# A change to a kernel

A Trainium2 kernel in Tile. Each change is traced through the code before it is run; then its result is given, and at the end why.

## The inputs

From the reference program:

~~~python
D_MODEL = 2048
BATCH = 1
SEQ = 256
DEPTH = 1
HEAD_DIM = 128
N_Q_HEADS = 8
N_KV_HEADS = 2
GQA_GROUP = N_Q_HEADS // N_KV_HEADS
ATTN_WIDTH = N_Q_HEADS * HEAD_DIM
KV_WIDTH = N_KV_HEADS * HEAD_DIM
WINDOW = 128
BLOCK = 128
SPAN = BLOCK + 2 * WINDOW
N_BUCKETS = 32
MAX_DISTANCE = 128
POOL_SIZES = (2, 4, 8, 16)
N_POOL_GROUPS = len(POOL_SIZES)
POOL_WIDTH = D_MODEL // 2
POOL_GROUP_WIDTH = POOL_WIDTH // N_POOL_GROUPS
SPLIT_WIDTHS = (ATTN_WIDTH, KV_WIDTH, KV_WIDTH, ATTN_WIDTH, POOL_WIDTH, POOL_WIDTH)
SPLIT_POINTS = tuple(int(s) for s in np.cumsum(SPLIT_WIDTHS)[:-1])
IN_WIDTH = int(sum(SPLIT_WIDTHS))
N_BRANCHES = 2
EPS = 1e-6
NEG_INF = -1e30
HEAD_DIM_A = 64
HQ_A = 16
HKV_A = 4
GQA_GROUP_2 = HQ_A // HKV_A
ROPE_THETA = 10000.0
H_B = 4
DK_B = D_MODEL // 2 // H_B
DV_B = D_MODEL // H_B
GK_RANK = 16
GK_NORMALIZER = 16.0
CHUNK = 64
D_FF = ((8 * D_MODEL // 3 + 255) // 256) * 256
CONV_WIDTH = 3
Q_A = HQ_A * HEAD_DIM_A
KV_A = HKV_A * HEAD_DIM_A
def setup_inputs(seed=0):
    out = dict(first_inputs(seed))
    for name, value in second_inputs(seed + 1).items():
        if name != "x":
            out[name + "_2"] = value
    return out
def setup_inputs(seed=0):
    import zlib
    import numpy as np
    out = dict(_drawn_inputs(seed))
    spreads = {}
    factors = {'rel_bias_table': 8.0,
     'pre_norm_g': 8.0,
     'post_norm_g': 8.0,
     'attn_sink': 8.0,
     'pool_scale': 8.0,
     'w_branch_attn': 4.642,
     'b_merge': 8.0,
     'mix_norm_pre_2': 5.105,
     'mix_norm_post_2': 8.0,
     'attn_sinks_2': 64.0,
     'b_gk_2': 4.331,
     'gla_norm_2': 8.0,
     'ffn_norm_pre_2': 21.434,
     'ffn_norm_post_2': 34.958,
     'conv_b_2': 21.545}
    for name, (base, spread) in spreads.items():
        noise = np.random.default_rng([zlib.crc32(name.encode()), seed]).standard_normal(out[name].shape)
        drawn = base * np.exp(spread * noise) if base else spread * noise
        out[name] = jnp.asarray(drawn.astype(out[name].dtype))
    for name, factor in factors.items():
        out[name] = (out[name] * factor).astype(out[name].dtype)
    return out
~~~

## The kernel

This version passes the check below. Parts that the changes do not touch are left out, as marked.

~~~python
import math
from collections import deque
from contextlib import ExitStack
import numpy as np
import concourse.bass as bass
import concourse.tile as tile
from concourse import mybir
F32 = mybir.dt.float32
F32R = mybir.dt.float32r
I32 = mybir.dt.int32
AF = mybir.ActivationFunctionType
ALU = mybir.AluOpType
AX = mybir.AxisListType
PSUM = bass.MemoryType.PSUM
DRAM = bass.MemoryType.DRAM
P = 128
S = 256
D = 2048
NCH = D // P
EPS = 1e-6
NEG = -1e30
DFF = 5632
POOL_SIZES = (2, 4, 8, 16)
MAGIC = 12582912.0
TWO_PI = 2.0 * math.pi
SLOTS = 47
LOOK = 4
DEPTH = {"start": 10, "one": 6, "two": 6, "ffn": 6, "down": 8}
GROUPS1 = ((0, 2), (2, 2), (4, 4), (8, 4), (12, 4))
GROUPS2 = ((0, 4), (4, 4), (8, 4), (12, 4))
NB2 = 11
VB2 = (7, 8, 9, 10)
ORDER2 = VB2 + (0, 1, 2, 3, 4, 5, 6)
NM = 0
NATIVE1 = (0.4, 0.4, 0.4, 0.4, 0.2)
NATIVE2 = (0.0, 0.0, 0.0, 0.0)
R_START = 0.6
R_ONE = 0.38
R_TWO = 0.6
R_DOWN = 0.5
LATENCY = 0.2
SLACK = -0.7
WIDTH = 4
RATE1 = 1
RATE2 = 2
TABLES = {AF.Exp: 0, AF.Sigmoid: 2, AF.Sqrt: 3, AF.Ln: 5, AF.Silu: 18, AF.Sin: 18}
def _buckets():
    rel = np.arange(-255, 257)
    n = np.abs(rel)
    large = np.zeros(512, np.int64)
    for i, v in enumerate(n):
        e = 8
        for j, edge in enumerate((8, 12, 16, 23, 32, 46, 64, 91)):
            if v >= edge:
                e = 8 + j
        large[i] = e
    return np.where(rel > 0, 16, 0) + np.where(n < 8, n, large), n
# ... lines 58 to 97 left out
    def __init__(self, b, eng, key):
        self.b, self.eng, self.key = b, eng, key
    def __getattr__(self, op):
        f = getattr(self.eng, op)
        def call(*a, **k):
            self.b.charge(self.key, op, a, k)
            return f(*a, **k)
        return call
class Machine:
    def __init__(self, b, nc):
        self.tensor = Clocked(b, nc.tensor, "pe")
        self.scalar = Clocked(b, nc.scalar, "act")
        self.vector = Clocked(b, nc.vector, "dve")
        self.gpsimd, self.sync = nc.gpsimd, nc.sync
class Task:
    def __init__(self, gen, ready):
        self.gen, self.ready, self.tick = gen, ready, 0
class Builder:
    def __init__(self, tc, es, I, out, dbg=None):
        self.tc, self.nc, self.I, self.out = tc, Machine(self, tc.nc), I, out
# ... lines 118 to 121 left out
        pool = lambda *a, **k: es.enter_context(tc.tile_pool(*a, **k))
# ... lines 123 to 131 left out
        self.tick = 0
        self.rate = RATE1
        self.ev = deque()
        self.drained = 0
        self.width = WIDTH
        self.order = []
        self.gq = deque()
        self.gacc = 0.0
        self.nacc = 0.0
        self.raws = {}
        self.h32 = [None] * 16
        self.n_dma = 0
        self.n_ent = 0
        self.halves = deque()
        self.n_split = 0
        self.look = LOOK
        self.depth = 6
        self.n_used = 0
    def nm(self, s):
        self.uid += 1
        return f"{s}{self.uid}"
    def act(self, dt=F32):
        return self.actp.tile([P, 4, S], dt, name=self.nm("a"), tag="act")
    def flat(self, t):
        return t.rearrange("p a b -> p (a b)")
    def s1(self):
        return self.s1p.tile([P, S], F32, name=self.nm("s"), tag="s1")
    def col(self):
        return self.colp.tile([P, 16], F32, name=self.nm("c"), tag="col")
    def mm(self):
        return self.mmp.tile([P, 4, S], F32, name=self.nm("mm"), tag="mm")
    def ms(self):
        return self.msp.tile([P, 512], F32, name=self.nm("ms"), tag="ms")
    def const(self, shape, dt=F32, name="k"):
        n = self.nm(name)
        return self.cst.tile(shape, dt, name=n, tag=n)
    def charge(self, key, op, a, k):
# ... lines 169 to 172 left out
        if key == "pe":
            rate = 2 if op == "transpose" else (1 if a[2].dtype == F32R else 4)
            cost = n * rate / 2400.0 + 0.0025
        elif key == "act":
            cost = 0.24 + n / 1200.0
            if op == "activation" and a[2] in TABLES and self.table != TABLES[a[2]]:
                self.table = TABLES[a[2]]
                cost += 1.28
        else:
            src = a[1] if len(a) > 1 and hasattr(a[1], "shape") else out
            m = 1
            for d in src.shape[1:]:
                m *= d
            cost = 0.065 + max(m, n) / 960.0
        clk = self.clk
        t = max(clk[key], clk["pe"] - 4.0, self.cur.ready if self.cur else 0.0)
        clk[key] = t + cost
        if self.cur:
            self.cur.ready = t + cost + LATENCY
    def run_piece(self, task):
        old, self.cur = self.cur, task
        try:
            return next(task.gen)
        except StopIteration:
            return False
        finally:
            self.cur = old
    def add_ev(self, gen):
        self.ev.append(Task(gen, self.clk["pe"]))
    def step(self):
        while self.ev:
            if self.run_piece(self.ev[0]) is not False:
                break
            self.ev.popleft()
        self.step_bg()
    def flush(self):
        while self.ev:
            t = self.ev.popleft()
            while self.run_piece(t) is not False:
                pass
    def step_bg(self):
# ... lines 214 to 226 left out
        return n
    def add_bg(self, gen, front=False):
        t = Task(gen, max(self.clk.values()) if front else self.clk["pe"])
        if front:
            self.bg.insert(0, t)
        else:
            self.bg.append(t)
    def drain(self, done=None):
        while self.bg and not (done and done()):
            self.drained += 1
            assert self.drained < 3000
            if not self.step_bg() and self.bg:
                self.clk["pe"] = max(self.clk["pe"], min(t.ready for t in self.bg[:self.width]) - SLACK)
    def plan_w(self, w, k0, c0, n=512, nk=4, ratio=0.0, native=0.0):
        for k in range(k0, k0 + nk, 2):
            ap = w[k * P:min(k + 2, k0 + nk) * P, c0:c0 + n].rearrange("(k p) c -> p k c", p=P)
            self.nacc += native
            whole = self.nacc >= 1.0
            self.nacc -= whole
            self.order.append(("n" if whole else "w", ap, (w.tensor.name, k, c0), n))
            self.gacc += ratio
            while self.gacc >= 1.0 and self.gq:
                self.gacc -= 1.0
                self.order.append(self.gq.popleft())
# ... lines 251 to 264 left out
    def issue(self):
        while self.n_dma < len(self.order) and self.n_dma < self.n_ent + self.depth:
            ent = self.order[self.n_dma]
            raw = self.flat(self.act())
            o = 0
            for ap in (ent[1] if ent[0] == "g" else [ent[1]]):
                a, b = ap.shape[1:]
                self.nc.sync.dma_start(raw[:, o:o + a * b].rearrange("p (a b) -> p a b", b=b), ap)
                o += a * b
            self.raws[self.n_dma] = raw
            self.n_dma += 1
    def advance(self):
        nc = self.nc
        ent = self.order[self.n_ent]
        raw = self.raws.pop(self.n_ent)
        if ent[0] == "w":
            n = ent[3]
            m = n * ent[1].shape[1]
            raw = raw[:, :m]
            hi, lo = self.flat(self.act(F32R))[:, :m], self.flat(self.act(F32R))[:, :m]
            nc.scalar.copy(hi, raw)
            nc.vector.tensor_tensor(lo, raw, hi, op=ALU.subtract)
            self.halves.append((ent[2], hi.rearrange("p (k c) -> p k c", c=n), lo.rearrange("p (k c) -> p k c", c=n)))
            self.n_split += 1
        elif ent[0] == "n":
            self.halves.append((ent[2], raw[:, :ent[3] * ent[1].shape[1]].rearrange("p (k c) -> p k c", c=ent[3]), None))
            self.n_split += 1
        else:
            _, _, j, k0 = ent
            w = j["width"]
            nk = 1024 // w
            if j["acc"] is None:
                j["acc"] = self.act()
            for k in range(nk):
                acc = self.flat(j["acc"])[:, k * w:(k + 1) * w]
                src = raw[:, k * w:(k + 1) * w]
                cc = self.cs[j["which"]][:, k0 + k:k0 + k + 1]
                if k0 == 0:
                    nc.vector.tensor_scalar(acc, src, cc, None, op0=ALU.mult)
                else:
                    nc.vector.scalar_tensor_tensor(acc, src, cc, acc, op0=ALU.mult, op1=ALU.add)
            if k0 + nk == NCH:
                a = self.flat(j["acc"])
                for k in range(1, nk):
                    nc.vector.tensor_tensor(a[:, :w], a[:, :w], a[:, k * w:(k + 1) * w], op=ALU.add)
                self.add_bg(self.finish(j), True)
        self.n_ent += 1
        self.issue()
    def finish(self, j):
        nc = self.nc
        acc = self.flat(j["acc"])
        yield
        q = 0
        for n, fin in j["runs"]:
            for i0 in range(0, n, 4):
                m = min(4, n - i0)
                ps = self.ms()
                for i in range(m):
# ... lines 323 to 328 left out
                self.mod_fin(fin, i0, red[:, :m])
        j["done"] = True
    def mod_fin(self, fin, i0, red):
        nc = self.nc
# ... lines 333 to 341 left out
        nc.vector.tensor_tensor(red, red, b, op=ALU.add)
        if kind == "scale":
            nc.vector.scalar_tensor_tensor(o, red, 1.0, ex, op0=ALU.add, op1=ALU.mult)
        else:
            nc.vector.tensor_tensor(o, red, ex, op=ALU.mult)
    def phase(self, name):
        self.depth = DEPTH[name]
        self.issue()
    def pump(self, upto):
        while self.n_split < upto and self.n_ent < len(self.order):
            self.advance()
    def half(self, w, k, c0):
        self.pump(self.n_used + self.look)
        key, hi, lo = self.halves.popleft()
        assert key == (w.tensor.name, k, c0), (key, w.tensor.name, k, c0)
        self.n_used += 1
        return hi, lo
    def mmul(self, out, lhsT, rhs, start, stop):
        self.nc.tensor.matmul(out, lhsT, rhs, start=start, stop=stop, skip_group_check=True)
    def have(self, xs, k):
        self.drain(lambda: xs[k] is not None)
        return xs[k]
    def blk_a(self, xs, w, c0, n, k0=0):
        acc = self.mm()
        for kc in range(n):
            if kc % 2 == 0:
                wh, wl = self.half(w, k0 + kc, c0)
            xh, xl = self.have(xs, k0 + kc)
            parts = ((wh, xh), (wh, xl), (wl, xh)) if wl else ((wh, self.h32[k0 + kc]),)
            for j in range(4):
                for p, (a, b) in enumerate(parts):
                    self.mmul(acc[:, j, :], a[:, kc % 2, j * P:(j + 1) * P], b,
                              kc == 0 and p == 0 and j % 2 == 0, kc == n - 1 and p == len(parts) - 1)
            self.step()
        return acc
    def blk_b(self, xs, w, c0, n, k0=0):
        acc = self.mm()
        av = acc.rearrange("p (t a) b -> p t (a b)", t=2)
        for kc in range(n):
            if kc % 2 == 0:
                wh, wl = self.half(w, k0 + kc, c0)
            xh, xl = self.have(xs, k0 + kc)
            parts = ((wh, xh), (wh, xl), (wl, xh)) if wl else ((wh, self.h32[k0 + kc]),)
            for t in range(2):
                for p, (b, a) in enumerate(parts):
                    self.mmul(av[:, t, :], a[:, t * P:(t + 1) * P], b[:, kc % 2, :],
                              kc == 0 and p == 0, kc == n - 1 and p == len(parts) - 1)
            self.step()
        return acc
    def blk_split(self, xs, w, c0, n, tail, after):
        acc = self.mm()
        av = acc.rearrange("p (t a) b -> p t (a b)", t=2)
        held, ahead = {}, 0
        for ts, ks in (((0, 1), range(n - tail)), ((0,), range(n - tail, n)), ((1,), range(n - tail, n))):
            for kc in ks:
                if ts[0] == 0 and kc % 2 == 0:
                    held[kc] = self.half(w, kc, c0)
                wh, wl = held[kc & -2]
                xh, xl = xs[kc]
                for t in ts:
                    for p, (b, a) in enumerate(((wh, xh), (wh, xl), (wl, xh))):
                        self.mmul(av[:, t, :], a[:, t * P:(t + 1) * P], b[:, kc % 2, :],
                                  kc == 0 and p == 0, kc == n - 1 and p == 2)
                self.step()
                if ts[0] and kc % 2:
                    del held[kc & -2]
                    ahead += 1
                    self.pump(self.n_used + self.look + ahead)
            if len(ts) == 1:
                after(ts[0], av[:, ts[0], :])
    def pairs_split(self, w, cols, n, parts):
        held = {}
        for t in range(2):
            self.drain(lambda: self.h_ok[t] > 0)
            for b in range(0, len(cols), 2):
                acc = self.mm()
                av = acc.rearrange("p (t a) b -> p t (a b)", t=2)
                for m in range(2):
                    for kc in range(n):
                        if t == 0 and kc % 2 == 0:
                            held[b + m, kc] = self.half(w, kc, cols[b + m])
                        wh, wl = held[b + m, kc & -2]
                        xh, xl = self.h_new[kc]
                        for p, (d, a) in enumerate(((wh, xh), (wh, xl), (wl, xh))):
                            self.mmul(av[:, m, :], a[:, t * P:(t + 1) * P], d[:, kc % 2, :],
                                      kc == 0 and p == 0, kc == n - 1 and p == 2)
                        self.step()
                for m in range(2):
                    if t == 0:
                        parts.append(self.act())
                    pv = parts[b + m].rearrange("p (t a) b -> p t (a b)", t=2)
                    self.nc.scalar.copy(pv[:, t, :], av[:, m, :])
    def blk_kv(self, xs, w, c0, n, k0=0):
        acc = self.mm()
        for kc in range(n):
            if kc % 2 == 0:
                wh, wl = self.half(w, k0 + kc, c0)
            xh, xl = self.have(xs, k0 + kc)
            parts = ((wh, xh), (wh, xl), (wl, xh)) if wl else ((wh, self.h32[k0 + kc]),)
            last = len(parts) - 1
            for j in range(2):
                for p, (a, b) in enumerate(parts):
                    self.mmul(acc[:, j, :], a[:, kc % 2, j * P:(j + 1) * P], b,
                              kc == 0 and p == 0 and j == 0, kc == n - 1 and p == last)
            for t in range(2):
                for p, (b, a) in enumerate(parts):
                    self.mmul(acc[:, 2 + t, :], a[:, t * P:(t + 1) * P], b[:, kc % 2, 256:512],
                              kc == 0 and p == 0 and t == 0, kc == n - 1 and p == last)
            self.step()
        return acc
    def split(self, src):
        hi, lo = self.act(F32R), self.act(F32R)
        self.nc.scalar.copy(hi, src)
        self.nc.vector.tensor_tensor(lo, src, hi, op=ALU.subtract)
        return hi, lo
    def split_to(self, xs, g, src):
        hi, lo = self.split(src)
        for c in range(4):
            xs[4 * g + c] = (hi[:, c, :], lo[:, c, :])
    def rsqrt(self, out, src, scale, n):
        for _ in self.gen_rsqrt(out, src, scale, n):
            pass
    def gen_rsqrt(self, out, src, scale, n):
        nc = self.nc
        new = self.col if n <= 16 else self.s1
        v, y, t = new(), new(), new()
        nc.vector.tensor_scalar(v[:, :n], src, scale, EPS, op0=ALU.mult, op1=ALU.add)
        nc.scalar.activation(t[:, :n], v[:, :n], AF.Sqrt)
        yield
        nc.vector.reciprocal(y[:, :n], t[:, :n])
        nc.vector.tensor_tensor(t[:, :n], y[:, :n], y[:, :n], op=ALU.mult)
        nc.vector.scalar_tensor_tensor(t[:, :n], t[:, :n], -0.5, v[:, :n], op0=ALU.mult, op1=ALU.mult)
        nc.vector.scalar_tensor_tensor(out, t[:, :n], 1.5, y[:, :n], op0=ALU.add, op1=ALU.mult)
    def bc(self, r, n=4):
        return r.unsqueeze(1).to_broadcast([P, n, S])
    def gen_h(self, xs, src, chunks, A, Sh, jobs=()):
        nc = self.nc
        while not all(self.jobs[j]["done"] for j in jobs) or any(src[j] is None for j in chunks):
            yield 0
        n = len(chunks)
        hf, hi, lo = self.act(), self.act(F32R), self.act(F32R)
        for c0 in range(0, n, 2):
            for c in range(c0, min(c0 + 2, n)):
                j = chunks[c]
                nc.scalar.activation(hf[:, c, :], src[j], AF.Identity, scale=A[:, j:j + 1], bias=Sh[:, j:j + 1])
            v = slice(c0, min(c0 + 2, n))
            nc.scalar.copy(hi[:, v, :], hf[:, v, :])
            nc.vector.tensor_tensor(lo[:, v, :], hf[:, v, :], hi[:, v, :], op=ALU.subtract)
            for c in range(c0, min(c0 + 2, n)):
                xs[chunks[c]] = (hi[:, c, :], lo[:, c, :])
                self.h32[chunks[c]] = hf[:, c, :]
    def load_rows(self, spec):
        nc = self.nc
        R = self.s1()
        nc.vector.memset(R[:, :P], 0.0)
        r0 = 0
        for name, ap, n in spec:
            nc.sync.dma_start(R[r0:r0 + n, :P], ap.rearrange("(n p) -> n p", p=P))
            r0 += n
        return R
    def take_cols(self, R, spec):
        nc = self.nc
        ps = self.ms()
        n = sum(s[2] for s in spec)
        nc.tensor.transpose(ps[:, :P], R[:, :P], self.ident)
        t = self.const([P, n], name="pc")
        nc.scalar.copy(t, ps[:, :n])
        r0 = 0
        for name, ap, k in spec:
            self.pc[name] = t[:, r0:r0 + k]
            r0 += k
        return t
    def gen_params(self):
        nc, I = self.nc, self.I
# ... lines 516 to 524 left out
        for r in rs:
            R = self.load_rows(r)
            yield 16
            self.take_cols(R, r)
    def gen_xn(self, a, r, dst, o, t):
        nc = self.nc
        nc.scalar.activation(a[:, o:o + 512], a[:, o:o + 512], AF.Copy, scale=r)
        yield
        ps = self.ms()
        for c in range(4):
            nc.tensor.transpose(ps[:, c * P:(c + 1) * P], a[:, o + c * P:o + (c + 1) * P], self.ident)
        yield
        nc.scalar.copy(dst[:, :, t * P:(t + 1) * P], ps.rearrange("p (a b) -> p a b", a=4))
    def setup(self):
        nc, I = self.nc, self.I
# ... lines 540 to 595 left out
        def rest():
            for g in range(1, 4):
                for t in range(2):
                    yield from self.gen_xn(xt[t][g // 2], rr[:, t:t + 1], xg[g], g % 2 * 512, t)
# ... lines 600 to 606 left out
    def gen_rope_tables(self):
        nc = self.nc
        pi = self.s1p.tile([P, S], I32, name=self.nm("pi"), tag="s1")
# ... lines 610 to 613 left out
        A, B, C, T = (w[:, i, :] for i in range(4))
        z = self.act()
        acc, U, V = z[:, 0, :], z[:, 1, :], z[:, 2, :]
        ts = lambda o, i, s, op, s2=None, op2=None: (
            e.tensor_scalar(o, i, s, None, op0=op) if s2 is None else e.tensor_scalar(o, i, s, s2, op0=op, op1=op2))
        def rnd(o, i, s):
            ts(o, i, s, ALU.mult, MAGIC, ALU.add)
            ts(o, o, MAGIC, ALU.subtract)
        def sub_mul(o, k, c, i):
            ts(V, k, c, ALU.mult)
            e.tensor_tensor(o, i, V, op=ALU.subtract)
# ... lines 625 to 643 left out
        e.tensor_tensor(acc, acc, V, op=ALU.subtract)
# ... lines 645 to 647 left out
        def wrap(o):
            rnd(C, o, 1.0 / TWO_PI)
            for pp in (p1, p2, p3):
                sub_mul(o, C, pp, o)
# ... lines 652 to 666 left out
    def gen_bias1(self):
        nc, I = self.nc, self.I
# ... lines 669 to 682 left out
        d = self.drp.tile([8, 512], F32, name="tv")
# ... lines 684 to 700 left out
    def gen_attn1(self, h):
# ... lines 702 to 704 left out
        K, V = self.KV[:, kvh, :], self.KV[:, 2:4, :]
        G = self.G[h]
# ... lines 707 to 739 left out
        for kc in range(2):
# ... lines 741 to 749 left out
    def gen_attn1_all(self):
        self.Y, self.ydone, self.ya = {}, [0, 0], [None] * 8
        for h in range(8):
            if h % 4 == 0:
                self.Y[h // 4] = self.act()
            self.add_bg(self.gen_attn1(h))
        yield
    def gen_pool(self):
        nc, I = self.nc, self.I
        self.yp = [None] * 8
        rc = self.act()
        nc.sync.dma_start(rc, I["k_rc"].partition_broadcast(P)[:, 0, :].rearrange("p (a b) -> p a b", a=4))
        for s in range(2):
# ... lines 763 to 768 left out
            for gg in range(2):
# ... lines 770 to 794 left out
                for kc in range(2):
                    for j in range(2):
                        for p, (a, b) in enumerate(((wh, 0), (wh, 2), (wl, 0))):
                            self.mmul(pv[:, j, :], a[:, gg * 2 + kc, j * P:(j + 1) * P], hl[:, b + kc, :],
                                      kc == 0 and p == 0 and j == 0, kc == 1 and p == 2)
                yield
                for j in range(2):
# ... lines 802 to 804 left out
                yield
            self.split_to(self.yp, s, y)
    def plan(self):
        I = self.I
        wa, wi = I["w_ada"][0], I["w_in"][0]
        wm2, w2 = I["w_mod_2"][0], I["w_in_2"][0]
        self.jobs = {}
        def add(name, *a, **k):
            self.jobs[name], ents = self.job(*a, **k)
            return ents
        def pair(tag, w, c0, n, which, sn, an, b, ex):
            return add(tag, w, 0, c0, n, which, [(n, (sn, b, 0, c0, "shift", None)), (n, (an, b, 16, c0, "scale", ex))],
                       pairs=2)
        def whole(tag, w, base, which, dst, b, boff, kind, ex):
            ents = []
            for i in range(2):
                ents += add(f"{tag}{i}", w, base, 8 * i, 8, which, [(8, (dst, b, boff, 8 * i, kind, ex))])
            return ents
        def row(tag, w, base, which):
            return [e for i in range(2) for e in add(f"{tag}{i}", w, base, 8 * i, 8, which, [])]
        def grouped(groups, cols, mods, after, native, first=None):
            for i, (c0, n) in enumerate(groups):
                nxt = deque(mods[i + 1]) if i + 1 < len(mods) else deque()
                last = i + 1 == len(groups)
                slots, rate, got = len(cols) - 2, len(nxt) / (len(cols) - 2), 0.0
                for w, col in (cols if i or not first else [cols[b] for b in first]):
                    got += rate
                    while nxt and got >= 1.0 - 1e-6:
                        got -= 1.0
                        self.order.append(nxt.popleft())
                    self.plan_w(w, c0, col, nk=n, ratio=after if last else 0, native=native[i])
                assert not nxt
        m1 = [pair(f"a{i}", wa, c0, n, 0, "S1", "A1", "b_ada", "pre") for i, (c0, n) in enumerate(GROUPS1)]
        m2 = [pair(f"b{i}", wm2, c0, n, 1, "S2", "A2", "b_mod", "mpre") for i, (c0, n) in enumerate(GROUPS2)]
        self.order += m1[0]
        self.gq.extend(row("gate", wa, 2 * D, 0))
        self.gq.extend(m2[0])
        grouped(GROUPS1, self.cols1(), m1, R_START, NATIVE1)
        for b in range(NM, 8):
            for k in range(4):
                self.plan_w(I["w_merge"][0], 4 * k, 512 * b, ratio=R_ONE)
        for b in range(4):
            for k in range(2):
                self.plan_w(I["w_branch_attn"][0], 4 * k, 512 * b, ratio=R_ONE)
            for k in range(2):
                self.plan_w(I["w_branch_pool"][0], 4 * k, 512 * b, ratio=R_ONE)
        for b in range(4):
            for k in range(4):
                self.plan_w(I["w_out"][0], 4 * k, 512 * b, ratio=R_ONE)
        assert not self.gq, len(self.gq)
        self.gacc = 0
        self.gq.extend(row("g1", wm2, 2 * D, 1))
        self.gq.extend(whole("sh2", wm2, 3 * D, 1, "S3", "b_mod", 48, "shift", None))
        self.gq.extend(whole("sc2", wm2, 4 * D, 1, "A3", "b_mod", 64, "scale", "fpre"))
        cols = self.cols2()
        grouped(GROUPS2, [(w2, c) for c in cols[:NB2]], m2, 0, NATIVE2, ORDER2)
        for i in list(range(NB2, 11)) + [15, 16, 17, 18]:
            for k in range(4):
                self.plan_w(w2, 4 * k, cols[i], ratio=R_TWO)
        for b in range(4):
            for k in range(2):
                self.plan_w(I["w_branch_attn_2"][0], 4 * k, 512 * b, ratio=R_TWO)
        for i in [11, 12, 13, 14, 19, 20, 21, 22]:
            for k in range(4):
                self.plan_w(w2, 4 * k, cols[i], ratio=R_TWO)
        for b in range(4):
            for k in range(4):
                self.plan_w(I["w_branch_gla_2"][0], 4 * k, 512 * b, ratio=R_TWO)
        for b in range(4):
            for k in range(4):
                self.plan_w(I["w_out_2"][0], 4 * k, 512 * b, ratio=R_TWO)
        assert not self.gq, len(self.gq)
        self.gacc = 0
        for b in range(11):
            for k in range(4):
                self.plan_w(I["w_up_2"][0], 4 * k, 512 * b)
            for k in range(4):
                self.plan_w(I["w_up_2"][0], 4 * k, DFF + 512 * b)
        self.gq.extend(row("g2", wm2, 5 * D, 1))
        for b in range(4):
            for k in range(11):
                self.plan_w(I["w_down_2"][0], 4 * k, 512 * b, ratio=R_DOWN)
        assert not self.gq
    def cols1(self):
        I = self.I
        return [(I["w_in"][0], 512 * b) for b in range(9)] + [(I["w_merge"][0], 512 * b) for b in range(NM)]
    def cols2(self):
        return [512 * i for i in range(11)] + [5648 + 512 * i for i in range(12)]
    def need(self, *names):
        for n in names:
            j = self.jobs[n]
            self.drain(lambda: j["done"])
            assert j["done"], n
    def run(self):
        self.plan()
        self.setup()
        self.block1()
        self.block2()
        self.ffn()
    def gen_load(self, dst, src):
        for t in range(2):
            for hf in range(2):
                a = self.flat(self.act())
                self.nc.sync.dma_start(a, src[t * P:(t + 1) * P, hf * 1024:(hf + 1) * 1024])
                dst[t].append(a)
                yield 2
    def gen_row(self, tag, post, bias, off, dst):
        nc = self.nc
        for i in range(2):
            j = self.jobs[f"{tag}{i}"]
            g, bm = self.flat(self.act()), self.flat(self.act())
            nc.sync.dma_start(g, post.partition_broadcast(P)[:, 0, i * 1024:(i + 1) * 1024])
            o = off + i * 1024
            nc.sync.dma_start(bm, bias.partition_broadcast(P)[:, 0, o:o + 1024])
            yield 10
            while not j["done"]:
                yield 0
            for q in range(2):
                s = slice(q * 512, (q + 1) * 512)
                ps = self.ms()
                nc.tensor.matmul(ps, self.ones, self.flat(j["acc"])[:, s], start=True, stop=True)
                yield
                nc.vector.tensor_tensor(bm[:, s], ps, bm[:, s], op=ALU.add)
                nc.vector.tensor_tensor(g[:, s], bm[:, s], g[:, s], op=ALU.mult)
                dst.append(g[:, s])
                yield
    def groups(self, groups, cols, kind, src, An, Sn, tag, final, first=()):
        nc = self.nc
        part = [None] * len(cols)
        A, Sh = self.modc[An], self.modc[Sn]
        def hgen(i):
            c0, n = groups[i]
            return self.gen_h(self.h, src, list(range(c0, c0 + n)), A, Sh, (f"{tag}{i}",))
# ... lines 938 to 960 left out
    def block1(self):
        nc, I = self.nc, self.I
# ... lines 963 to 965 left out
        def final(b, acc, part):
# ... lines 967 to 990 left out
            else:
                for _ in ev_gate(part, part, b - 9):
                    pass
                gates.append(part)
        gates = []
        def ev_gate(acc, s, b):
            for c in range(4):
                nc.scalar.activation(s[:, c, :], acc[:, c, :], AF.Sigmoid,
                                     bias=self.pc["b_merge"][:, 4 * b + c:4 * b + c + 1])
                if c % 2:
                    yield
        self.groups(GROUPS1, self.cols1(),
                    lambda b: self.blk_kv if b == 2 else self.blk_a, self.xn, "A1", "S1", "a", final)
        self.xn = None
        self.phase("one")
        for b in range(NM, 8):
            acc = self.blk_a(self.h, I["w_merge"][0], 512 * b, 16)
            gates.append(self.act())
            self.add_ev(ev_gate(acc, gates[b], b))
        self.mark("merge")
        self.drain()
        self.h = None
        self.G1, xs = [], [[], []]
        self.add_bg(self.gen_row("gate", I["post_norm_g"], I["b_ada"], 2 * D, self.G1))
        self.add_bg(self.gen_load(xs, I["x"][0]))
        mg = [None] * 16
        for b in range(4):
            self.add_ev(self.ev_mul(self.blk_a(self.ya, I["w_branch_attn"][0], 512 * b, 8), gates[b]))
            self.add_ev(self.ev_sum(mg, b, self.blk_a(self.yp, I["w_branch_pool"][0], 512 * b, 8), gates[b], gates[4 + b]))
        self.ya = self.yp = None
        self.mark("branch")
        self.x1d = self.drp.tile([S, D], F32, name="x1d")
        self.xn = [None] * 16
        self.h = [None] * 16
        self.w_out(mg, I["w_out"][0], self.G1, xs, self.x1d, self.xn, "A2", "S2", 1, ("b0",))
        self.mark("wout")
    def mark(self, what):
        if self.drained:
            print(what, "drained", self.drained)
        self.drained = 0
    def ev_mul(self, acc, g):
        self.nc.vector.tensor_tensor(g, acc, g, op=ALU.mult)
        yield
    def ev_sum(self, mg, b, acc, ga, gb):
        nc = self.nc
        nc.vector.tensor_tensor(gb, acc, gb, op=ALU.mult)
        yield
        nc.vector.tensor_tensor(ga, ga, gb, op=ALU.add)
        yield
        self.split_to(mg, b, ga)
    def w_out(self, mg, w, G, xs, dst, xn, An, Sn, nh, jobs):
        nc = self.nc
# ... lines 1043 to 1046 left out
        def view(t):
            return t.rearrange("p (t a) b -> p t (a b)", t=2)
        def square(av, b, t):
            junk = self.flat(self.act())
            nc.scalar.activation(junk[:, :512], av, AF.Square, accum_out=ssq[:, 4 * t + b:4 * t + b + 1])
        def ev(acc, b):
            av, yv = view(acc), view(ys[b])
            for t in range(2):
                square(av[:, t, :], b, t)
                nc.vector.tensor_tensor(yv[:, t, :], av[:, t, :], G[b], op=ALU.mult)
                yield
        hf, xg = [None] * 4, [None] * 4
        def tail(t, av):
            square(av, 3, t)
            nc.vector.tensor_tensor(view(ys[3])[:, t, :], av, G[3], op=ALU.mult)
            s, r = self.col(), self.col()
            nc.vector.tensor_reduce(s[:, :1], ssq[:, 4 * t:4 * t + 4], axis=AX.X, op=ALU.add)
            yield from self.gen_rsqrt(r[:, :1], s[:, :1], 1.0 / D, 1)
            junk = self.flat(self.act())
            for b in range(4):
                x = xs[t][b // 2][:, (b % 2) * 512:(b % 2 + 1) * 512]
                nc.vector.scalar_tensor_tensor(x, view(ys[b])[:, t, :], r[:, :1], x, op0=ALU.mult, op1=ALU.add)
                nc.scalar.activation(junk[:, :512], x, AF.Square, accum_out=ssx[:, 4 * t + b:4 * t + b + 1])
            nc.vector.tensor_reduce(s[:, 1:2], ssx[:, 4 * t:4 * t + 4], axis=AX.X, op=ALU.add)
            yield from self.gen_rsqrt(r[:, 1:2], s[:, 1:2], 1.0 / D, 1)
            diag = self.s1()[:, :P]
            nc.vector.tensor_scalar(diag, self.ident, r[:, 1:2], None, op0=ALU.mult)
            yield
            v = slice(t * P, (t + 1) * P)
            A, Sh = self.modc[An], self.modc[Sn]
            pss = []
            for g in range(4):
                ps = self.ms()
                for c in range(4):
                    o = (g % 2) * 512 + c * P
                    nc.tensor.matmul(ps[:, c * P:(c + 1) * P], xs[t][g // 2][:, o:o + P], diag, start=True, stop=True)
                yield
                pv = ps.rearrange("p (a b) -> p a b", a=4)
                if t == 0:
                    if g < nh:
                        hf[g] = (self.act(), self.act(F32R), self.act(F32R))
                    else:
                        xg[g] = self.act()
                if g >= nh:
                    nc.scalar.copy(xg[g][:, :, v], pv)
                    if t == 1:
                        for c in range(4):
                            xn[4 * g + c] = xg[g][:, c, :]
                    yield
                    continue
                f, hi, lo = hf[g]
                for c in range(4):
                    j = 4 * g + c
                    a, b = A[:, j:j + 1], Sh[:, j:j + 1]
                    if c % 2:
                        nc.vector.tensor_scalar(f[:, c, v], pv[:, c, :], a, b, op0=ALU.mult, op1=ALU.add)
                    else:
                        nc.scalar.activation(f[:, c, v], pv[:, c, :], AF.Identity, scale=a, bias=b)
                nc.scalar.copy(hi[:, :, v], f[:, :, v])
                nc.vector.tensor_tensor(lo[:, :, v], f[:, :, v], hi[:, :, v], op=ALU.subtract)
                for c in range(4):
                    self.h_new[4 * g + c] = (hi[:, c, :], lo[:, c, :])
                    if t == 1:
                        self.h[4 * g + c] = self.h_new[4 * g + c]
                self.h_ok[t] = g + 1
                yield
            for hh in range(2):
                nc.sync.dma_start(dst[t * P:(t + 1) * P, hh * 1024:(hh + 1) * 1024], xs[t][hh])
        for b in range(3):
            acc = self.blk_b(mg, w, 512 * b, 16)
            if b == 0:
                self.drain(lambda: len(G) == 4 and len(xs[1]) == 2)
            ys.append(self.act())
            self.add_ev(ev(acc, b))
        nc.vector.memset(dummy, 1.0)
        nc.scalar.activation(dummy, dummy, AF.Sqrt)
        ys.append(self.act())
        self.need(*jobs)
        self.drain()
        self.blk_split(mg, w, 1536, 16, 16, lambda t, av: self.add_bg(tail(t, av), True))
    def gen_rope(self, q, n):
        nc = self.nc
        for pr in range(n // 2):
            ps = self.ms()
            qs = q[:, 2 * pr:2 * pr + 2, :]
            nc.tensor.matmul(ps, self.rot, qs, start=True, stop=True)
            yield
            t = self.act()
            tv = t[:, 0:2, :]
            nc.vector.tensor_tensor(tv, ps.rearrange("p (a b) -> p a b", a=2), self.bc(self.sin, 2), op=ALU.mult)
            nc.vector.tensor_tensor(qs, qs, self.bc(self.cos, 2), op=ALU.mult)
            nc.vector.tensor_tensor(qs, qs, tv, op=ALU.add)
            yield
    def gen_attn2_setup(self):
# ... lines 1141 to 1144 left out
        for c in range(2):
            ps = self.ms()
            for s in range(2):
                nc.tensor.matmul(ps[:, s * S:(s + 1) * S], self.sel[s], self.KV2[:, c, :], start=True, stop=True)
            yield
            nc.scalar.copy(self.KD[:, 2 * c:2 * c + 2, :], ps.rearrange("p (a b) -> p a b", a=2))
# ... lines 1151 to 1160 left out
    def gen_attn2(self, h):
# ... lines 1162 to 1166 left out
        K = self.KD[lo:lo + 64, kvh, :]
        V = self.KV2[:, 2:4, kvh * 64:(kvh + 1) * 64]
        lg = self.ms()
        nc.tensor.matmul(lg[:, 0:P], q[:, 0:P], K[:, 0:P], start=True, stop=True)
        nc.tensor.matmul(lg[:, P:384], q[:, P:S], K, start=True, stop=True)
        yield
        pt = self.flat(self.act())
# ... lines 1174 to 1176 left out
        nc.vector.scalar_tensor_tensor(p, lg[:, :384], 0.125, self.mask2, op0=ALU.mult, op1=ALU.add)
        nc.vector.tensor_reduce(c[:, 0:1], p[:, 0:P], axis=AX.X, op=ALU.max)
        nc.vector.tensor_reduce(c[:, 1:2], p[:, P:384], axis=AX.X, op=ALU.max)
        nc.vector.tensor_scalar(c[:, 2:4], c[:, 0:2], sk, -1.0, op0=ALU.max, op1=ALU.mult)
        rng = ((0, P), (P, 384))
        for i, (a, b) in enumerate(rng):
# ... lines 1183 to 1207 left out
        nc, I = self.nc, self.I
# ... lines 1209 to 1228 left out
        for kc in range(16):
# ... lines 1230 to 1263 left out
    def gen_gla(self, pair):
# ... lines 1265 to 1294 left out
        for hh in range(2):
# ... lines 1296 to 1334 left out
            for dp in range(2):
                po = self.ms()
                for j in range(2):
                    e = (2 * dp + j) * P
                    VB = self.VB[hd]
# ... lines 1340 to 1362 left out
    def block2(self):
        nc, I = self.nc, self.I
        w = I["w_in_2"][0]
        cols = self.cols2()
        self.Q2, self.QB, self.KB = [], [], []
        self.VB, self.OG, self.ob = [], [], [None] * 16
        self.B = [None, None]
        self.oa2 = [None] * 8
        def place(i, t):
            if i < 2:
                self.Q2.append(t)
            elif i == 2:
                self.KV2 = t
                self.add_bg(self.gen_attn2_setup())
            elif i < 5:
                self.QB.append(t)
            elif i < 7:
                self.KB.append(t)
            else:
                self.VB.append(t.rearrange("p (t a) b -> p t (a b)", t=2))
        def final(b, acc, part):
            nc.vector.tensor_tensor(part, acc, part, op=ALU.add)
            place(b, part)
        def kind(i):
            return self.blk_kv if i == 2 else (self.blk_b if 7 <= i < 11 else self.blk_a)
        def ev_act(acc, t, fn):
            nc.scalar.activation(t, acc, fn)
            yield
        self.rate = RATE2
        self.phase("two")
        self.groups(GROUPS2, [(w, c) for c in cols[:NB2]], kind, self.xn, "A2", "S2", "b", final, VB2)
        self.xn = None
        self.mark("grp2")
        for i in range(NB2, 11):
            acc = kind(i)(self.h, w, cols[i], 16)
            t = self.act()
            self.flush()
            nc.scalar.copy(t, acc)
            place(i, t)
        def gate(i, fn, dst):
            acc = self.blk_a(self.h, w, cols[i], 16)
            t = self.act()
            dst.append(t)
            self.add_ev(ev_act(acc, t, fn))
        ga, gb = [], []
        for i in range(15, 19):
            gate(i, AF.Sigmoid, ga)
        self.flush()
        self.drain(lambda: self.oa2[7] is not None)
        self.mark("attn2")
        for b in range(4):
            self.add_ev(self.ev_mul(self.blk_a(self.oa2, I["w_branch_attn_2"][0], 512 * b, 8), ga[b]))
        self.oa2 = None
        for i in range(11, 15):
            gate(i, AF.Silu, self.OG)
        for i in range(19, 23):
            gate(i, AF.Sigmoid, gb)
        self.flush()
        self.mark("pre")
        self.drain(lambda: self.ob[15] is not None)
        self.mark("w_in2")
        self.h = None
        mg = [None] * 16
        G, xs = [], [[], []]
        self.add_bg(self.gen_row("g1", I["mix_norm_post_2"], I["b_mod_2"], 2 * D, G))
        self.add_bg(self.gen_load(xs, self.x1d))
        for b in range(4):
            self.add_ev(self.ev_sum(mg, b, self.blk_a(self.ob, I["w_branch_gla_2"][0], 512 * b, 16), ga[b], gb[b]))
        self.ob = None
        self.flush()
        self.x2d = self.drp.tile([S, D], F32, name="x2d")
        self.h = [None] * 16
        self.w_out(mg, I["w_out_2"][0], G, xs, self.x2d, None, "A3", "S3", 4, ("sh20", "sh21", "sc20", "sc21"))
        self.mark("wout2")
    def ev_conv(self, acc, t, ch0):
        nc = self.nc
        for c in range(4):
            j = ch0 + c
            cw = [self.pc[f"cw{i}"][:, j:j + 1] for i in range(3)]
            nc.scalar.activation(t[:, c, :], acc[:, c, :], AF.Identity, scale=cw[2], bias=self.pc["cb"][:, j:j + 1])
            nc.vector.scalar_tensor_tensor(t[:, c, 1:], acc[:, c, :S - 1], cw[1], t[:, c, 1:], op0=ALU.mult, op1=ALU.add)
            nc.vector.scalar_tensor_tensor(t[:, c, 2:], acc[:, c, :S - 2], cw[0], t[:, c, 2:], op0=ALU.mult, op1=ALU.add)
            yield
    def ev_gate(self, acc, t, b):
        yield from self.ev_conv(acc, t, 4 * b)
        self.nc.scalar.activation(t, t, AF.Silu)
        yield
    def ev_val(self, acc, ga, mid, b):
        t = self.act()
        yield from self.ev_conv(acc, t, 44 + 4 * b)
        self.nc.vector.tensor_tensor(ga, ga, t, op=ALU.mult)
        yield
        self.split_to(mid, b, ga)
        yield
    def ffn(self):
        nc, I = self.nc, self.I
# ... lines 1459 to 1461 left out
        for b in range(11):
            ga = self.act()
            self.add_ev(self.ev_gate(self.blk_a(self.h, w, 512 * b, 16), ga, b))
            self.add_ev(self.ev_val(self.blk_a(self.h, w, DFF + 512 * b, 16), ga, mid, b))
        self.h = None
        self.phase("down")
# ... lines 1468 to 1474 left out
        nc.scalar.activation(dummy, dummy, AF.Sqrt)
        ys, raw = [], deque()
        def square(av, b, t):
            junk = self.flat(self.act())
            nc.scalar.activation(junk[:, :512], av, AF.Square, accum_out=ssq[:, 4 * t + b:4 * t + b + 1])
        def gated(src, b, t):
            nc.vector.tensor_tensor(ys[b][:, t, :], src, G[b], op=ALU.mult)
        def tail(t, av):
            square(av, 3, t)
            gated(av, 3, t)
            s, r = self.col(), self.col()
            nc.vector.tensor_reduce(s[:, :1], ssq[:, 4 * t:4 * t + 4], axis=AX.X, op=ALU.add)
            yield from self.gen_rsqrt(r[:, :1], s[:, :1], 1.0 / D, 1)
            for b in range(4):
                x = xs[t][b // 2][:, (b % 2) * 512:(b % 2 + 1) * 512]
                nc.vector.scalar_tensor_tensor(x, ys[b][:, t, :], r[:, :1], x, op0=ALU.mult, op1=ALU.add)
                nc.sync.dma_start(self.out[0, t * P:(t + 1) * P, b * 512:(b + 1) * 512], x)
        def ev(acc, b):
            av = acc.rearrange("p (t a) b -> p t (a b)", t=2)
            for t in range(2):
                square(av[:, t, :], b, t)
                yield
                if len(G) > b:
                    gated(av[:, t, :], b, t)
                else:
                    nc.scalar.copy(ys[b][:, t, :], av[:, t, :])
                    raw.append((b, t))
                yield
        def late():
            while len(G) < 4:
                yield 0
            while raw:
                b, t = raw.popleft()
                gated(ys[b][:, t, :], b, t)
                yield
# ... lines 1510 to 1519 left out
def layer_kernel(tc, I, out, dbg=None):
    with ExitStack() as es:
        b = Builder(tc, es, I, out, dbg)
        with tc.manual_schedule():
            b.run()
_INS = ["x", "c", "rel_bias_table", "w_ada", "b_ada", "pre_norm_g", "post_norm_g", "w_in", "attn_sink",
# ... lines 1526 to 1529 left out
def kernel(**inputs):
# ... lines 1531 to 1535 left out
    for name, a in list((n, inputs[n]) for n in _INS) + list(_consts().items()):
        a = np.ascontiguousarray(a)
        arrays[f"in_{name}_dram"] = a
        args[name] = nc.dram_tensor(f"in_{name}_dram", a.shape, mybir.dt.from_np(a.dtype), kind="ExternalInput").ap()
    out = nc.dram_tensor("out_0_dram", (1, S, D), F32, kind="ExternalOutput").ap()
# ... lines 1541 to 1545 left out
~~~

## The check

Each version is built for the chip and then run in the instruction-level simulator with its race detector on. The run must end, and the outputs must be finite and agree with the reference within bounds. A version can fail by a data race, a semaphore race, a deadlock, NaN or inf, wrong values, a read of memory that it has not written, or a refusal by the build. The simulator fills memory that was never written with NaN and refuses most reads of bytes that still belong to an earlier tile. Tile gives a tile its slot at its first write; tiles of one tag take their slots in the order in which the code first writes them, while other ready work may be reordered; a deadlock over slots is found when the kernel is built.

## Change 1, to the kernel above

~~~diff
--- before.py
+++ after.py
@@ -25,6 +25,7 @@
 TWO_PI = 2.0 * math.pi
 SLOTS = 47
 LOOK = 4
+LOOK2 = 8
 DEPTH = {"start": 10, "one": 6, "two": 6, "ffn": 6, "down": 8}
 GROUPS1 = ((0, 2), (2, 2), (4, 4), (8, 4), (12, 4))
 GROUPS2 = ((0, 4), (4, 4), (8, 4), (12, 4))
@@ -35,8 +36,8 @@
 NATIVE1 = (0.4, 0.4, 0.4, 0.4, 0.2)
 NATIVE2 = (0.0, 0.0, 0.0, 0.0)
 R_START = 0.6
-R_ONE = 0.38
-R_TWO = 0.6
+R_ONE = 0.45
+R_TWO = 0.7
 R_DOWN = 0.5
 LATENCY = 0.2
 SLACK = -0.7
@@ -1113,6 +1114,8 @@
             for hh in range(2):
                 nc.sync.dma_start(dst[t * P:(t + 1) * P, hh * 1024:(hh + 1) * 1024], xs[t][hh])
         for b in range(3):
+            if b == 1:
+                self.look = LOOK2
             acc = self.blk_b(mg, w, 512 * b, 16)
             if b == 0:
                 self.drain(lambda: len(G) == 4 and len(xs[1]) == 2)
@@ -1124,6 +1127,7 @@
         self.need(*jobs)
         self.drain()
         self.blk_split(mg, w, 1536, 16, 16, lambda t, av: self.add_bg(tail(t, av), True))
+        self.look = LOOK
     def gen_rope(self, q, n):
         nc = self.nc
         for pr in range(n // 2):
~~~

### Trace

1. Hunks in order. `LOOK2 = 8` is a new constant. `R_ONE` goes 0.38→0.45 and `R_TWO` 0.6→0.7, which moves "g" entries in `self.order`, hence act-tag tiles. In `w_out`, `self.look = LOOK2` is set before block b = 1, and `self.look = LOOK` is restored after `blk_split`. The look feeds `pump`, and so the number of live hi/lo act tiles. No PSUM tag, shape or semaphore line is edited.

2. Do the rates still empty `gq`? `row` gives 2 jobs and m2[0] one. If a job of width 1024 takes one k per entry, that is 48 entries (job's lines are left out). `gacc` grows faster, so the queue empties sooner, and `assert not self.gq` is only easier to meet. The order stays consistent, because the same list drives `issue` and `advance`. `need("b0")` is met earlier. This closes.

3. Do the keys still match? `half` pops in plan order, and `pump` only splits further ahead in the same deque. `assert key == ...` holds for any look. Closed.

4. Units. `plan_w` makes entries of two k-chunks by 512 columns, 1024 fp32 per partition, one `act` tile. `advance` adds hi and lo, two more tiles, and `raw` lives until the subtract producing lo. `issue` keeps `n_ent + depth` entries loaded. After `phase("one")` the depth is 6, so when lo of an entry is first written, six raws precede it in code order, its own included. `SLOTS = 47` is read as the act tag's count; the pool line in `__init__` is left out.

5. `blk_b`, b = 1 and 2, look 8. `pump(n_used + 8)` gives at most 8 pairs, 16 tiles. Add raws 6, mg 8 (four groups, hi and lo), G 2 (`gen_row` appends halves of two g tiles), xs 4, ys up to 3, junk 1: 40. This fits 47.

6. `blk_split` is called with n = 16, tail = 16. The first range is empty; t = 0 fills `held` with all 8 pairs. At the first half 8 pairs are live; at kc = 8, 12; at kc = 14, 8 held plus 7 queued, 15 pairs, 30 tiles. With raws 6, mg 8, G 2, xs 4, ys 3 the sum is 53. Is that already a cycle? The t = 1 matmuls need only held halves and mg, so PE can proceed and release pairs while ACT and DVE wait. An excess here alone does not prove a deadlock.

7. t = 1: after kc = 1, `del held[0]`, `ahead = 1`, `pump(8 + 8 + 1)`: 7 held, 9 queued. After kc = 7: 4 held, 12 queued. After kc = 15: 0 held, `pump(24)`, 16 queued. Always 16 pairs, 32 tiles. By the last trip mg is releasable, so the PE argument of step 6 has nothing left to give.

8. Count at that last split's lo. The queue holds 32, all for later matmuls of block2. Raws: 6. `tail(1)` is added only by `after` following this loop, so what it reads is live: ys 4, G 2 (`G[3]` and the tile holding it stay; the other is counted next), xs[1] 2. G's first tile may be past its last read, since `G[0..2]` are used in `ev`.

9. Step 8 corrects the G count: `G[0]`, `G[1]` share tile 0, finished by `ev` before `blk_split`. So G is 1 here. The sum is 32 + 6 + 4 + 1 + 2 = 45, plus `tail(0)`: before it finishes, xs[0] adds 2, making 47, with junk 1 live from its first square until its last. Once it reaches its groups it also adds up to hf 3 and xg 3, which `tail(1)` writes into again: 51 with xs[0] released.

10. Does the excess arise, and can it resolve? With look 4 the same sum is 24 + 6 + 7 + 6 = 43 plus xs[0] 2 and junk: it fits. With look 8, either `tail(0)` places its six tiles before the last splits, or they come after them while all 32 halves and six raws remain. Then the first writes of xg/hf on ACT or DVE wait for slots held by queued halves (read only by later matmuls, which need `h_new` from this same tail) and by ys/xs, released by `tail(1)` behind it. Raws could be released only by further `advance` calls, and these come later. Nothing releases.

11. In block2's `w_out` nh is 4: hf wants 12 tiles, hi and lo of them lasting into ffn. Beside 32 halves and 6 raws this is worse.

12. Forecast: rates and keys close; the enlarged look over-commits the 47 act slots while `tail` still needs new ones. The slot cycle is met first in block1's `w_out`, at the build. Left-out parts of `groups` could only shift where the tiles are asked for.

Verdict before the run: it deadlocks (chance of passing: 6 in 100).

### Result

The version deadlocked.

~~~text
DeadlockException: Deadlock detected!
Tile a1062_6745 (needed by I-6747, InstTensorCopy from kernel.py::105) is waiting for a slot of tag 'act' of pool 'act' (bufs=47); all of that tag's slots are held by a1000_6516, a1001_6517, a1005_6534, a1007_6538, a1008_6539, a1010_6550, a1011_6551, a1015_6568, a1016_6569, a1018_6580, a1019_6581, a1023_6598, a1024_6599, a1026_6610, a1027_6611, a1031_6628, a1032_6629, a1034_6646, a1035_6647, a1038_6655, a1039_6656, a1041_6667, a1042_6668, a1046_6685, a1047_6686, a1049_6697, a1050_6698, a1052_6710, a1053_6713, a1054_6715, a1055_6716, a1056_6719, a1057_6727, a1058_6728, a1059_6731, a1060_6740, a [cut]
If the tiles on a line above must be live at the same time, raise bufs= for their tag or give some of them another tag.
  line 1545, in kernel: with _tile.TileContext(nc) as tc:
~~~

## Trying a fix

Steps 7 and 10 find the over-commitment of the 47 act slots in blk_split. Likely a1062_6745 is the hi of a further look-ahead split, behind pairs such as a1057_6727, a1058_6728, rather than a tail tile; the list is cut. LOOK must return before blk_split.

~~~diff
--- before.py
+++ after.py
@@ -1127,6 +1127,6 @@
         self.need(*jobs)
         self.drain()
+        self.look = LOOK
         self.blk_split(mg, w, 1536, 16, 16, lambda t, av: self.add_bg(tail(t, av), True))
-        self.look = LOOK
     def gen_rope(self, q, n):
         nc = self.nc
~~~

Blocks 1 and 2 keep LOOK2, where step 5 counts 40 tiles. blk_split starts with seven pairs split ahead; pump then adds nothing until kc = 8, where n_split equals what LOOK = 4 gives. From there the live pairs match the passing kernel, in both w_out calls. The remaining risk is R_ONE and R_TWO, which move accumulator tiles earlier; block2 has not been built with them yet. Chance of passing: 85 in 100.

The patched version deadlocked.

~~~text
DeadlockException: Deadlock detected!
Tile a1026_6631 (needed by I-6632, InstActivation from kernel.py::105) is waiting for a slot of tag 'act' of pool 'act' (bufs=47); all of that tag's slots are held by a1002_6546, a1003_6547, a1005_6558, a1007_6562, a1008_6563, a1010_6574, a1011_6575, a1014_6590, a1015_6592, a1016_6593, a1017_6596, a1018_6610, a1019_6611, a1020_6614, a1021_6617, a1022_6620, a1023_6622, a1024_6623, a1025_6626, a771_5000, a776_5035, a780_5067, a785_5102, a803_5228, a812_5295, a813_5296, a847_5569, a848_5570, a878_5830, a879_5831, a909_6065, a910_6066, a929_6183, a969_6359, a979_6403, a980_6404, a982_6421, a983_64 [cut]
If the tiles on a line above must be live at the same time, raise bufs= for their tag or give some of them another tag.
  line 1545, in kernel: with _tile.TileContext(nc) as tc:
~~~

### A second try, on top of the first

The first try was right about the split's look but fell short: the queued halves no longer crowd out tail(0), yet its first tile finds no slot. I-6632, an activation, is likely square's, wanting junk a1026_6631 at t = 1, kc = 2. The readable names and the code suggest 24 halves (seven held pairs, five block2 pairs ending in a1023_6622 and a1024_6623), six raws, one accumulator, mg 8, xs 4, ys 3, G 1: 47; the list is cut. Halves split ahead under LOOK2 let pump add nothing before kc = 8, so ACT and DVE clocks are likely less advanced, and add_bg's max(self.clk.values()) starts tail before mg's first group is free. The repair must let LOOK2's surplus run out in block 2, whose first eight chunks consume it, so blk_split starts as in the passing kernel.

~~~diff
--- before.py
+++ after.py
@@ -1115,6 +1115,5 @@
                 nc.sync.dma_start(dst[t * P:(t + 1) * P, hh * 1024:(hh + 1) * 1024], xs[t][hh])
         for b in range(3):
-            if b == 1:
-                self.look = LOOK2
+            self.look = LOOK2 if b == 1 else LOOK
             acc = self.blk_b(mg, w, 512 * b, 16)
             if b == 0:
~~~

Block 1 still splits eight ahead. In block 2 pump pauses until the queue is back at LOOK, then splits one pair per pair used, so blk_split meets the queue and, likely, the clock offsets of the passing kernel, and tail(0) starts as late as there. That kernel is itself close to 47, so a small clock shift could matter. R_TWO's earlier accumulators in block2 remain unproved. Chance of passing: 66 in 100.

The patched version passed the check.

The run confirms the two edits together, simulated and not run on a chip. For the check the patch cures the slot fault, by lowering demand. It gives up `LOOK2` in block 2 and in `blk_split`; block 1 and both rates keep the change. That the clock estimates delayed `tail(0)` is a guess resting partly on left-out lines and stays unproven. `ahead` still raises the look in `blk_split`, another place to mend. The first try's "The remaining risk is R_ONE and R_TWO" is false: the patch that passed keeps both rates and differs from that try only in block 2's look. The second try's "the queued halves no longer crowd out tail(0)" is false by its own count: five queued pairs hold 10 of the 47 slots while the junk tile waits.

## Why change 1 failed

The deciding rule is printed in the first message: with every slot of a tag held, a new tile waits. `ahead` grows without a pop, so held and queued pairs together stay at look + 8 through the second pass. `LOOK = 4` kept that at 12 pairs, against 16. The second failure likely adds a demand: at 12 pairs the tail's first tile must also find a slot. The patch that passed differs from the first try only in block 2's look, so what was split before `blk_split` matters as well.

On a chip. The build stops while the instructions are being ordered, so no program exists and nothing reaches a chip.

The trace in hindsight. The forecast of a deadlock was right, and step 7 decided it: with `ahead` the lookahead reaches 16 pairs.

Step 8 is false in "ys 4": `ys[3]` is first written in `tail`, so 3 are live before it. Steps 8 and 9 also omit the likely mod accumulator, so the sum with xs[0] is still 47 before `junk`.

Step 10 is false that the waiting tiles were "the first writes of xg/hf": the ids of the first message fit the hi of a split. Its sum for look 4 leaves out `mg`, so it holds only once `mg` is free: the second run, with look 4 inside `blk_split`, likely ran out at `junk` before that. When the tail starts decides it too.

Step 6's doubt about 53 tiles is answered only in part: the ids suggest that point was passed. Step 2 rested on the left-out `job`. Step 11's excess was not run; the patched version built both `w_out` calls without it.

To carry over. When a prefetch depth grows around a loop that holds its operands for a second pass, add held and queued tiles at each trip to every other live tile of the tag, the loop's own operands included, plus the next new tile, whether it belongs to the prefetch or to a tail that can already start, and compare with the tag's slots. Where the sum is larger, ask whether work that needs no new slot can free one first.
